# A change to a kernel

A Trainium2 kernel in Tile. Each change is traced through the code before it is run; then its result is given, and at the end why.

## The inputs

From the reference program:

~~~python
D_MODEL = 1024
BATCH = 1
SEQ = 128
DEPTH = 2
DEC_BATCH = 1
DEC_SEQ = 512
PAST_LEN = 256
GRID_W = 64
N_EVEN = (DEPTH + 1) // 2
N_ODD = DEPTH // 2
ATT_HEAD_DIM = 64
ATT_HEADS = D_MODEL // (2 * ATT_HEAD_DIM)
ATT_KV_HEADS = ATT_HEADS // 4
ATT_GROUP = ATT_HEADS // ATT_KV_HEADS
ATT_Q_DIM = ATT_HEADS * ATT_HEAD_DIM
ATT_KV_DIM = ATT_KV_HEADS * ATT_HEAD_DIM
DN_KEY_DIM = 128
DN_VAL_DIM = 128
DN_HEADS = D_MODEL // (2 * DN_VAL_DIM)
DN_QK_DIM = DN_HEADS * DN_KEY_DIM
DN_V_DIM = DN_HEADS * DN_VAL_DIM
SSM_INNER = 2 * D_MODEL
SSM_HEAD_DIM = 64
SSM_HEADS = SSM_INNER // SSM_HEAD_DIM
SSM_GROUPS = 8
SSM_STATE = 128
MLP_HIDDEN = 4 * D_MODEL
CONV_K = 3
CHUNK = 64
Q_BLOCK = 128
ROPE_THETA = 10000.0
NORM_EPS = 1e-6
DT_MIN = 0.001
DT_MAX = 0.1
EVEN_SPLITS = (ATT_Q_DIM, ATT_KV_DIM, ATT_KV_DIM, 2 * DN_QK_DIM + DN_V_DIM, DN_V_DIM, 2 * DN_HEADS, 2 * DN_HEADS)
ODD_SPLITS = (SSM_INNER, SSM_INNER + 2 * SSM_GROUPS * SSM_STATE, 2 * SSM_HEADS)
~~~

The reference program's inputs, by name, type and shape:

~~~text
x_prompt: float32 [1, 128, 1024]
x_sample: float32 [1, 512, 1024]
c: float32 [1, 1024]
cache_attn_k: float32 [1, 1, 256, 2, 64]
cache_attn_v: float32 [1, 1, 256, 2, 64]
state_delta: float32 [1, 1, 2, 4, 128, 128]
state_ssm: float32 [1, 1, 2, 32, 64, 128]
c_ctx: float32 [1024]
norm_mix_g: float32 [2, 1024]
norm_mlp_g: float32 [2, 1024]
w_mod: float32 [2, 1024, 6144]
b_mod: float32 [2, 6144]
w_mlp_in: float32 [2, 1024, 4096]
w_mlp_out: float32 [2, 4096, 1024]
w_in_even: float32 [1, 1024, 2832]
attn_q_norm_g: float32 [1, 64]
attn_k_norm_g: float32 [1, 64]
delta_conv_w: float32 [1, 3, 1536]
delta_a_log: float32 [1, 2, 4]
delta_dt_bias: float32 [1, 2, 4]
delta_norm_g: float32 [1, 128]
w_out_even: float32 [1, 1024, 1024]
w_in_odd: float32 [1, 1024, 6208]
ssm_conv_w: float32 [1, 3, 4096]
ssm_conv_b: float32 [1, 4096]
ssm_a_log: float32 [1, 2, 32]
ssm_dt_bias: float32 [1, 2, 32]
ssm_d: float32 [1, 32]
ssm_norm_g: float32 [1, 2048]
w_out_odd: float32 [1, 2048, 1024]
final_norm_g: float32 [1024]
~~~

## The kernel

This version passes the check below. Parts that the changes do not touch are left out, as marked.

~~~python
from contextlib import ExitStack, nullcontext
from itertools import islice
import numpy as np
import concourse.bacc as bacc
import concourse.bass as bass
import concourse.tile as tile
from concourse import mybir
from concourse.bass_utils import run_bass_kernel_spmd
F32 = mybir.dt.float32
F32R = mybir.dt.float32r
I32 = mybir.dt.int32
AF = mybir.ActivationFunctionType
# ... lines 13 to 16 left out
P = 128
D = 1024
KT = D // P
NCTX, NLAT = 128, 512
NTOK = NCTX + NLAT
NT = NTOK // P
EPS = 1e-6
PC = 644
HP = PC // 2
TOFF = [1] + [130 + P * i for i in range(4)]
CTX_P, LAT_P = slice(1, 129), slice(130, 642)
CTX_U, LAT_U = slice(0, 128), slice(128, 640)
HU = NTOK // 2
REUSE = "tile"
# ... lines 31 to 85 left out
def _params(i):
    cols, index, pos = [], {}, 0
    def put(key, a):
        nonlocal pos
        a = np.ascontiguousarray(a, np.float32) if a.dtype == np.float32 else a
        a = a.reshape(P, -1)
        index[key] = (pos, pos + a.shape[1])
        cols.append(a)
        pos += a.shape[1]
    def row(key, v):
        put(key, np.broadcast_to(np.asarray(v).reshape(1, -1), (P, np.asarray(v).size)))
    cond = np.stack([_fm(i["c_ctx"]), _fm(i["c"][0])], axis=2)
# ... lines 98 to 106 left out
    put("dcw", i["delta_conv_w"][0].reshape(3, 12, P).transpose(2, 1, 0))
    put("scw", i["ssm_conv_w"][0].reshape(3, 32, P).transpose(2, 1, 0))
    put("scb", _fm(i["ssm_conv_b"][0]))
    put("dg", _fm(i["delta_norm_g"][0]))
    put("dsk", _fm(np.repeat(i["ssm_d"][0], 64)))
    row("kg", np.concatenate([i["attn_k_norm_g"][0]] * 2))
    row("qg", np.concatenate([i["attn_q_norm_g"][0]] * 8))
# ... lines 114 to 117 left out
    return np.concatenate(cols, axis=1), index
def _consts():
    cols, index, pos = [], {}, 0
    def put(key, a):
        nonlocal pos
        a = np.asarray(a, np.float32).reshape(P, -1)
        index[key] = (pos, pos + a.shape[1])
        cols.append(a)
        pos += a.shape[1]
    r = np.arange(P)
    k, m = r[:, None], r[None, :]
    put("ident", np.eye(P))
    put("stat", np.full((P, 1), 1.0 / 32.0))
    put("up", k <= m)
    put("lo", k >= m)
    put("sup", k < m)
    put("slo", k > m)
    t = np.arange(NLAT)
    inv = (np.float32(10000.0) ** (-np.arange(0, 32, 2, dtype=np.float32) / np.float32(32))).astype(np.float32)
    ar = ((t // 64).astype(np.float32)[:, None] * inv).astype(np.float32)
    ac = ((t % 64).astype(np.float32)[:, None] * inv).astype(np.float32)
    c = np.concatenate([np.cos(ar), np.cos(ar), np.cos(ac), np.cos(ac)], axis=1)
    s = np.concatenate([-np.sin(ar), np.sin(ar), -np.sin(ac), np.sin(ac)], axis=1)
    put("cos", c.reshape(4, P, 64).transpose(1, 0, 2))
    put("sin", s.reshape(4, P, 64).transpose(1, 0, 2))
    small = pos
    lev = []
    for s in (1, 2, 4, 8, 16, 32):
        same = (k // (2 * s)) == (m // (2 * s))
        u = same & ((k // s) % 2 == 0) & ((m // s) % 2 == 1)
        lev.append(np.stack([u, u.T], axis=1))
    put("lev", np.stack([u.any(axis=1) for u in lev[1:]], axis=1))
    put("bm", (k // 32) == (m // 32))
    put("lvn", np.stack([-u.any(axis=2).astype(np.float32) for u in lev[1:5]], axis=1))
    compact = lambda a: np.concatenate([a[32 * i:32 * i + 32, 32 * i:32 * i + 32] for i in range(4)], axis=0)
# ... lines 153 to 158 stand in the diff
        self.turn, self.share = 0, False
        self.sqb = 2
        self.behind = None
        self.mlast = None
        self.pins = []
        self.widx, self.pidx, self.cidx, self.csmall = widx, pidx, cidx, csmall
        self.taps = taps or {}
    def tap(self, name, ap):
        if name in self.taps:
            self.nc.sync.dma_start(out=self.taps[name], in_=ap)
    def par(self, key, n=None):
        a, b = self.pidx[key]
        v = self.prm[:, a:b]
        return v if n is None else v.rearrange("p (a b) -> p a b", b=n)
    def cst(self, key):
        a, b = self.cidx[key]
        if b <= self.csmall:
            return self.con[:, a:b]
        return self.con2[:, a - self.csmall:b - self.csmall]
    def rsqrt(self, pool, out, ms, shape, post=1.0):
# ... lines 179 to 182 left out
        v.tensor_scalar(out=out.bitcast(I32), in0=i, scalar1=-1, scalar2=0x5F3759DF, op0=ALU.mult, op1=ALU.add)
        for n in range(3):
            v.tensor_tensor(out=a, in0=out, in1=out, op=ALU.mult)
            v.scalar_tensor_tensor(out=a, in0=a, scalar=-0.5, in1=ms, op0=ALU.mult, op1=ALU.mult)
            v.scalar_tensor_tensor(out=out, in0=a, scalar=1.5, in1=out, op0=ALU.add, op1=ALU.mult)
        if post != 1.0:
            v.tensor_scalar(out=out, in0=out, scalar1=post, scalar2=None, op0=ALU.mult)
    def softplus(self, out, x, e, z, q):
        nc, v = self.nc, self.nc.vector
        v.scalar_tensor_tensor(out=e, in0=x, scalar=-1.0, in1=x, op0=ALU.mult, op1=ALU.max)
        nc.scalar.activation(out=e, in_=e, func=AF.Exp, scale=-1.0)
        v.tensor_scalar(out=z, in0=e, scalar1=2.0, scalar2=None, op0=ALU.add)
# ... lines 195 to 198 left out
        for n in (13, 11, 9, 7, 5, 3):
            v.scalar_tensor_tensor(out=e, in0=e, scalar=1.0 / n, in1=q, op0=ALU.add, op1=ALU.mult)
        v.scalar_tensor_tensor(out=z, in0=e, scalar=1.0, in1=z, op0=ALU.add, op1=ALU.mult)
        v.tensor_scalar(out=e, in0=x, scalar1=0.0, scalar2=None, op0=ALU.max)
        v.scalar_tensor_tensor(out=out, in0=z, scalar=2.0, in1=e, op0=ALU.mult, op1=ALU.add)
    def wload(self, key, n, pool=None):
        t = (pool or self.raw).tile([P, KT * n if pool else 2048], F32, name="wraw", tag="wraw")
        o = self.widx[key]
        with self.tc.issue_after(self.behind.ins) if self.behind else nullcontext():
            self.nc.sync.dma_start(out=t[:, :KT * n], in_=self.io["wall"][o:o + P * KT * n].rearrange("(p x) -> p x", p=P))
        return t[:, :KT * n].rearrange("p (k c) -> p k c", c=n)
    def wpart(self, raw, c, m=P, pool=None):
        pool = pool or self.wp
        hi = pool.tile([P, KT, m], F32R, name="whi", tag="whi")
        lo = pool.tile([P, KT, m], F32R, name="wlo", tag="wlo")
        self.nc.scalar.copy(out=hi, in_=raw[:, :, c:c + m])
        self.turn += 1
        eng = self.nc.gpsimd if self.share and self.turn % 2 else self.nc.vector
        eng.tensor_tensor(out=lo, in0=raw[:, :, c:c + m], in1=hi.bitcast(F32), op=ALU.subtract)
        return hi, lo
# ... lines 219 to 221 left out
    def gemm(self, w, xs, hf, half, m=P):
        ps = self.pg.tile([P, 512], F32, name="gps", tag="g")[:m, :half]
# ... lines 224 to 236 left out
    def stage(self, keys, xs, half, evac, tail=None, side=None):
        for i in range(0, len(keys), 2):
            tiles = []
            for key in keys[i:i + 2]:
                tiles += self.wblock(key)
                if side:
                    next(side, None)
            for hf in range(2):
                for j, w in enumerate(tiles):
                    evac(2 * i + j, hf, self.gemm(w, xs, hf, half))
                if tail and i + 2 >= len(keys):
                    tail(hf)
# ... lines 249 to 255 stand in the diff
            in1=self.par(("bmod", layer))[:, m:m + n].rearrange("p (m o) -> p m o", o=1).to_broadcast([P, n, 2]), op=ALU.add)
    def mod_steps(self, todo, landing, pool=None, after=None):
        nc = self.nc
        if pool:
            sel = pool.tile([P, 2, 32], F32, name="msel")
            nc.vector.memset(sel, 0.0)
            for j in range(2):
                nc.vector.memset(sel[:, j, j:j + 1], 1.0)
        raws, n = [], 2 * len(todo)
# ... lines 265 to 268 left out
        for i in range(n + 1):
            if i < n:
# ... lines 271 to 273 left out
                nc.sync.dma_start(out=raw, in_=self.io["wall"][o:o + P * 2048].rearrange("(p x) -> p x", p=P))
                raws.append(raw.rearrange("p (k c) -> p k c", c=512))
            if i:
# ... lines 277 to 280 left out
                for k in range(0 if i % 2 else 4, 4 if i % 2 else KT):
# ... lines 282 to 284 left out
                    for j, a in enumerate(acc):
                        w = self.condst[:, k, j:j + 1]
                        if k:
                            nc.vector.scalar_tensor_tensor(out=a, in0=x, scalar=w, in1=a, op0=ALU.mult, op1=ALU.add)
                        else:
                            with self.tc.issue_after(after().ins) if i == 1 else nullcontext():
                                nc.scalar.activation(out=a, in_=x, func=AF.Copy, scale=w)
                if i % 2 == 0:
                    for j, a in enumerate(acc):
# ... lines 294 to 296 left out
    def mod_first(self, pools, gates):
        nc = self.nc
        n = 0
        for c in range(4):
# ... lines 301 to 303 left out
            for kh in range(2):
                raw = pools[n % len(pools)].tile([P, 2048], F32, name="wraw", tag="wraw")
                n += 1
                o = self.widx["mod0", c, kh]
                self.behind = nc.sync.dma_start(out=raw, in_=self.io["wall"][o:o + P * 2048].rearrange("(p x) -> p x", p=P))
                raws.append(raw.rearrange("p (k m c) -> p k m c", k=4, c=P))
            if c == 3:
                self.setup_rest()
            ps = self.pmod.tile([P, 512], F32, name="modps", tag="mod")
            for k in range(KT):
# ... lines 314 to 320 stand in the diff
            nc.vector.tensor_tensor(out=cut(self.mod[0][:, 0:16, :]), in0=t.rearrange("p (q m c) -> p q m c", q=2, c=32)[:, :, :, 0:2],
                                    in1=cut(b).to_broadcast([P, 2, 2, 2]), op=ALU.add)
    def modv(self, layer, chunk):
        return self.mod[layer][:, chunk * 8:chunk * 8 + 8, :]
    def setup(self):
        nc, tc, ctx = self.nc, self.tc, self.ctx
        pool = lambda n, b, **k: ctx.enter_context(tc.tile_pool(name=n, bufs=b, **k))
        self.cp = pool("const", 1)
        self.small = pool("small", 1)
        self.raw = pool("raw", 2)
        self.dr = pool("dr", 1, space=DRAM)
        npr = self.io["prm"].shape[1]
        self.prm = self.cp.tile([P, npr], F32, name="prm")
        self.con = self.cp.tile([P, self.csmall], F32, name="con")
        first = self.pidx["gmix", 0][1], self.cidx["stat"][1]
        self.early = ((self.prm, self.io["prm"], first[0]), (self.con, self.io["cst"][:, :self.csmall], first[1]))
        dst, src, n = self.early[0]
        nc.scalar.dma_start(out=dst[:, :n], in_=src[:, :n])
        self.ident = self.cst("ident")
# ... lines 340 to 344 left out
        t = self.small.tile([P, 16], F32, name="condt")
        nc.scalar.activation(out=t, in_=self.par("cond"), func=AF.Tanh, scale=0.5)
        nc.vector.tensor_scalar(out=t, in0=t, scalar1=1.0, scalar2=0.5, op0=ALU.add, op1=ALU.mult)
        nc.vector.tensor_tensor(out=self.condst[:, :, 0:2], in0=t.rearrange("p (a b) -> p a b", b=2), in1=self.par("cond", 2), op=ALU.mult)
    def setup_rest(self):
        nc = self.nc
        with self.tc.issue_after(self.behind.ins):
            for dst, src, n in self.early:
                nc.sync.dma_start(out=dst[:, n:], in_=src[:, n:])
        a, _ = self.pidx["dcw"]
        _, b = self.pidx["scb"]
        nc.vector.tensor_scalar(out=self.prm[:, a:b], in0=self.prm[:, a:b], scalar1=0.5, scalar2=None, op0=ALU.mult)
    def token_r(self, pool, tiles, n, hf, square=True, last=False):
# ... lines 358 to 364 left out
        else:
            ps = self.pn.tile([P, 512], F32, name="stps", tag="n")
            for k, x in enumerate(tiles):
                sq = pool.tile([P, HU], F32, name="sq", tag="sq", bufs=self.sqb)
# ... lines 369 to 374 left out
            pins.append(pin)
# ... lines 376 to 378 left out
        pc = self.pn.tile([P, 512], F32, name="stc", tag="n")
        for t, (a, b) in enumerate(cuts):
            for i, st in enumerate(sts):
                pin = nc.tensor.matmul(pc[:b - a, t:t + 1], st[:, a:b], self.cst("stat"), start=i == 0, stop=i == len(sts) - 1)
        pins.append(pin)
        ms = pool.tile([P, 3], F32, name="ms", tag="ms", bufs=2)
        r = pool.tile([P, 3], F32, name="rr", tag="rr", bufs=2)
# ... lines 386 to 397 left out
    def modulate(self, layer, gain, csh, csc, hpool, pool, padded, tiles=None, cuts=1, rbs=None):
# ... lines 399 to 406 left out
        hh, hl = tiles or [[hpool.tile([P, PC], F32R, name=n, tag=f"{n}{k}") for k in range(KT)] for n in ("hh", "hl")]
# ... lines 408 to 427 left out
    def split_into(self, h, l, src):
        self.nc.scalar.copy(out=h, in_=src)
        self.nc.vector.tensor_tensor(out=l, in0=src, in1=h.bitcast(F32), op=ALU.subtract)
    def residual(self, m, hf, ps, gate):
        x = self.xt[:, m, :]
        for dst, src, q in (((slice(0, 128), slice(0, 128), 0), (slice(128, HU), slice(128, HU), 1)), ((slice(HU, NTOK), slice(0, HU), 1),))[hf]:
            self.nc.vector.scalar_tensor_tensor(out=x[:, dst], in0=ps[:, src], scalar=gate[:, m, q:q + 1], in1=x[:, dst], op0=ALU.mult, op1=ALU.add)
    def mlp(self, layer, xs, gate, hid, tail, side=None):
        nc = self.nc
        for b in range(4):
            hh = [hid.tile([P, NTOK], F32R, name="hidh", tag=f"hidh{i}") for i in range(KT)]
# ... lines 439 to 469 left out
    def pools(self, es, *specs):
        out = []
        for name, bufs, side in specs:
            k = dict(space=PSUM) if side is None else dict(side=side)
            out.append(es.enter_context(self.tc.tile_pool(name=name, bufs=bufs, reuse_waits=REUSE, **k)))
        return out
    def even(self):
        nc, io = self.nc, self.io
# ... lines 478 to 483 left out
        with ExitStack() as e1:
# ... lines 485 to 487 left out
            with ExitStack() as e2:
# ... lines 489 to 492 left out
                with self.tc.issue_after(xload.ins):
                    dst, src, n = self.early[1]
# ... lines 495 to 506 left out
                for b, (n, c0) in enumerate(blocks):
                    hi, lo = watt[0] if b == 0 else self.wpart(self.wload(("att", b), n, wa), 0, n, wa)
                    for t in range(NT):
                        ps = self.pg.tile([P, 512], F32, name="atps", tag="g")
                        for k in range(KT):
                            for q, (x, w) in enumerate(((xs[0], hi), (xs[0], lo), (xs[1], hi))):
                                nc.tensor.matmul(ps[:, :n], x[k][:, TOFF[t]:TOFF[t] + P], w[:, k, :],
                                                 start=k == 0 and q == 0, stop=k == KT - 1 and q == 2)
                        nc.scalar.copy(out=qkv[:, t, c0:c0 + n], in_=ps[:, :n])
                self.behind = None
                self.gates(xp, self.pmod, qkv, gt)
            ev2, = self.pools(es, ("ev2", 1, "left"))
            dn = store(ev2, range(4))
            ota = [ev2.tile([P, NTOK], F32, name=f"ota{j}", tag=f"ota{j}") for j in range(4)]
            eak = ExitStack()
            ak, = self.pools(eak, ("ak", 1, "left"))
            with ExitStack() as e2:
                ap, mraw, tp, self.pg, pm, self.pmod, pat = self.pools(
# ... lines 525 to 530 left out
        with eak, ExitStack() as e1:
            cp, *sets, self.pout, psc, pat, at = self.pools(
                e1, ("con2", 1, "right"), ("pdn0", 2, None), ("pdn1", 2, None), ("pdno", 1, None), ("psc", 2, None), ("pat", 1, None), ("at", 1, "left"))
            self.con2 = cp.tile([P, io["cst"].shape[1] - self.csmall], F32, name="con2")
            nc.scalar.dma_start(out=self.con2, in_=io["cst"][:, self.csmall:])
            sets = list(zip(self.pools(e1, ("dn1", 1, "right"), ("dn0", 1, "right")), sets))
            att = self.attention(at, psc, pat, qkv, keys, ota)
            for ch in "0abcdefghi123":
                if ch in "0123":
                    self.delta_head(*sets[1 - int(ch) % 2], int(ch), dn[int(ch)], gt)
                else:
                    for _ in range(AS):
                        next(att, None)
            for _ in att:
                assert False
        hes, xes, e1 = ExitStack(), ExitStack(), ExitStack()
        hp, = self.pools(hes, ("mh0", 1, "right"))
        xp, self.wp = self.pools(xes, ("xt0", 1, "right"), ("w_m0", 5, "right"))
        self.xt = xp.tile([P, KT, NTOK], F32, name="xt")
        nc.scalar.dma_start(out=self.xt, in_=io["xt"])
        hh, hl = [], []
        for k, tags in enumerate((("dk0", "dv0"), ("dz0", "ota0"), ("dk1", "dv1"), ("dz1", "ota1"),
                                  ("dk2", "dv2"), ("dz2", "ota2"), ("ota3", "dq0"), ("dk3", "dv3"))):
            src = ota[k] if k < 4 else dn[k - 4]["o"]
            for x, tag in zip((hh, hl), tags):
                x.append(ev2.tile([P, PC if tag[1] in "qz" else NTOK], F32R, name="op", tag=tag)[:, :NTOK])
            self.split_into(hh[k], hl[k], src)
        np_, self.pn, self.pg = self.pools(e1, ("mn0", 1, "left"), ("pn1", 4, None), ("pg2", 4, None))
        xs, half = self.modulate(0, ("gmlp", 0), 3, 4, hp, np_, False)
        gate = self.modv(0, 2)
        self.stage([("oute", c) for c in range(4)], (hh, hl), HU, lambda m, hf, ps: self.residual(m, hf, ps, gate), half)
        e1.close()
        es.close()
        self.tap("x0m", self.xt)
        with ExitStack() as e1:
            np_, hid, mraw, self.pn, self.pmod, self.pg = self.pools(
                e1, ("on0", 1, "right"), ("hid0", 1, "left"), ("mraw", 2, "left"), ("pn2", 3, None), ("pmod2", 1, None), ("pg3", 4, None))
            side = self.mod_steps([(0, 10), (0, 11)] + [(1, c) for c in range(12)], mraw, hid, lambda: self.mlast)
            ys, yhalf = None, []
            def tail(hf):
                if hf == 0:
                    for _ in side:
# ... lines 573 to 578 stand in the diff
        self.tap("x0", self.xt)
        return hes, xes, xs, self.wblock(("dt",), 64)[0]
    def delta_in(self, tp, pm, h, xs, dn, mods=()):
        nc, v = self.nc, self.nc.vector
        cw = self.par("dcw", 3)
        mods = iter(mods)
        kt = tp.tile([P, PC], F32, name="kt", tag="kt")
        vt = tp.tile([P, PC], F32, name="vt", tag="vt")
        w = self.wblock(("dn", h, 0))
        list(islice(mods, 3))
# ... lines 589 to 597 left out
        ss = tp.tile([P, 2, NT], F32, name="dss", tag="dss", bufs=2)
        for t in range(NT):
            pt = pm.tile([P, 512], F32, name="kvps", tag="m")
            c = slice(TOFF[t], TOFF[t] + P)
            for i, x in enumerate((dn["q"], kt, vt)):
                nc.tensor.transpose(pt[:, i * P:(i + 1) * P], x[:, c], self.ident)
            for i in range(2):
                jk = tp.tile([P, P], F32, name="djk", tag="djk", bufs=2)
# ... lines 606 to 608 left out
        v.tensor_scalar(out=ss, in0=ss, scalar1=EPS, scalar2=None, op0=ALU.add)
        rs = tp.tile([P, 2, NT], F32, name="drs", tag="drs", bufs=2)
# ... lines 611 to 614 left out
    def gates(self, tp, pm, qkv, gt):
# ... lines 616 to 619 left out
        row = lambda key: self.par(key).rearrange("p (o a) -> p o a", o=1).to_broadcast(sh)
        nc.scalar.activation(out=x, in_=raw[:, :, 0:8], func=AF.Tanh, scale=0.5)
        for d in range(2):
            v.tensor_scalar(out=gt["beta"][:, d], in0=x[:, :, d * 4:d * 4 + 4], scalar1=0.5, scalar2=0.5, op0=ALU.mult, op1=ALU.add)
        xa = tp.tile(sh, F32, name="gxa", tag="gxa")
        v.tensor_tensor(out=xa, in0=raw[:, :, 8:16], in1=row("ddtb"), op=ALU.add)
# ... lines 626 to 628 left out
        nc.scalar.activation(out=ea, in_=self.par("dalog"), func=AF.Exp)
        v.scalar_tensor_tensor(out=g, in0=g, scalar=-1.0, in1=ea.rearrange("p (o a) -> p o a", o=1).to_broadcast(sh), op0=ALU.mult, op1=ALU.mult)
        ps = pm.tile([P, 512], F32, name="gps", tag="mod")
        n = NT * 4
        for d in range(2):
            for q, key in enumerate((("up", "lo"), ("slo", "sup"))):
                nc.tensor.matmul(ps[:, (q * 2 + d) * n:(q * 2 + d + 1) * n], self.cst(key[d]), g[:, :, d * 4:d * 4 + 4], start=True, stop=True)
        v.tensor_copy(gt["gc"].rearrange("p a b c -> p (a b c)"), ps[:, 0:2 * n])
        nc.scalar.activation(out=gt["eg"].rearrange("p a b c -> p (a b c)"), in_=ps[:, 0:2 * n], func=AF.Exp)
        nc.scalar.activation(out=gt["ek"].rearrange("p a b c -> p (a b c)"), in_=ps[:, 2 * n:4 * n], func=AF.Exp)
        v.tensor_tensor(out=gt["db"], in0=gt["beta"][:, 0], in1=gt["beta"][:, 1], op=ALU.subtract)
        v.scalar_tensor_tensor(out=gt["neg"], in0=gt["eg"], scalar=-1.0, in1=gt["beta"], op0=ALU.mult, op1=ALU.mult)
        ps = pm.tile([P, 512], F32, name="gps", tag="mod")
        nc.tensor.transpose(ps[:2 * n, :P], gt["gc"].rearrange("p a b c -> p (a b c)"), self.ident)
        rows = tp.tile([2 * n, P], F32, name="grow", tag="grow")
        nc.scalar.copy(out=rows, in_=ps[:2 * n, :P])
        self.grow = self.dr.tile([2, NT, 4, P], F32, name="growd")
        nc.scalar.dma_start(out=self.grow.rearrange("a b c p -> (a b c) p"), in_=rows)
    def delta_head(self, dn, pd, h, st_, gt):
# ... lines 648 to 651 left out
        both = lambda name: dn.tile([P, 2, NT, P], F32, name=name, tag=name)
        bank = lambda: pd.tile([P, 512], F32, name="dps", tag="d")
# ... lines 654 to 686 left out
        flat = lambda x: x.rearrange("p e t c -> p (e t c)")
# ... lines 688 to 707 left out
        g.tensor_tensor(out=qk0, in0=dt, in1=bc5(self.cst("up")), op=ALU.mult)
        g.tensor_tensor(out=dt, in0=dt, in1=bc5(self.cst("lo")), op=ALU.mult)
# ... lines 710 to 723 left out
        def mixed(x, t, l):
            n = 1 << l
            y = x[:, 0, t, :]
            step = x[:, 1, t, :].offset - y.offset
# ... lines 728 to 740 left out
        for l in range(1, 5):
            py = bank()
# ... lines 743 to 770 left out
        for d in range(2):
            a, b = hv[d], hv[1 - d]
            py = bank()
# ... lines 774 to 812 left out
                po = self.pout.tile([P, 512], F32, name="ops", tag="o")
# ... lines 814 to 853 left out
    def att_prep(self, at, ak, pat, qkv):
        nc, v, g = self.nc, self.nc.vector, self.nc.gpsimd
        io = self.io
        a, _ = self.pidx["kg"]
# ... lines 858 to 911 left out
    def attention(self, at, psc, pacc, qkv, keys, ota):
        nc, v, g = self.nc, self.nc.vector, self.nc.gpsimd
        kst, vc, sel = keys
        bank = lambda: psc.tile([P, 512], F32, name="scps", tag="sc")
        halves = lambda ap: ap.rearrange("p (a b) -> p a b", a=2)
        ones = self.ones32[:, 0:1].to_broadcast([P, 64])
        scale = 64.0 ** -0.5
# ... lines 919 to 970 left out
        def back(kv, pr, qs, nm, qm):
# ... lines 972 to 984 left out
            sc = bank()
# ... lines 986 to 988 left out
            nc.scalar.activation(out=p[:, :256], in_=sc[:, :256], func=AF.Exp, scale=scale)
# ... lines 990 to 998 left out
            sums = []
            for i in range(2):
                ps = []
                for c in range(1, 7):
                    sc = bank()
                    weights(sc, i, c * P, LAT_U)
                    p = slot()
                    nc.scalar.activation(out=p, in_=sc, func=AF.Exp, scale=scale)
# ... lines 1007 to 1009 left out
                    elif c == 2:
                        sums.append(at.tile([P, 512], F32, name="asum", tag=f"asum{i}"))
                        g.tensor_tensor(out=sums[i], in0=first, in1=p, op=ALU.add)
                    else:
                        (v if (kv + pr == 2 and i) or c == 3 else g).tensor_tensor(out=sums[i], in0=sums[i], in1=p, op=ALU.add)
                    yield
            sc = bank()
            for t in range(4):
                for i in range(2):
                    nc.tensor.matmul(sc[:, t * 2 + i:t * 2 + i + 1], sums[i][:, t * P:(t + 1) * P], ones[:, 0:1], start=True, stop=True)
            r = at.tile([P, 8], F32, name="ar", tag="ar")
            v.reciprocal(out=r, in_=sc[:, 0:8])
            sc = bank()
            for t in range(4):
                for i in range(2):
                    nc.tensor.matmul(sc[rows[i], t * P:(t + 1) * P], r[:, t * 2 + i:t * 2 + i + 1].to_broadcast([P, 64]), self.ident, start=True, stop=True)
            nc.scalar.copy(out=sums[0], in_=sc)
            v.tensor_tensor(out=o[:, LAT_U], in0=acc, in1=sums[0], op=ALU.mult)
            yield
        pairs = [(kv, pr) for kv in range(2) for pr in range(2)]
        cur = []
        yield from front(*pairs[0], cur)
        for n, pair in enumerate(pairs):
            nxt = []
            ahead = front(*pairs[n + 1], nxt) if n < 3 else iter(())
            for i, _ in enumerate(back(*pair, *cur)):
                yield
                if i % 2 == 0:
                    next(ahead, None)
            for _ in ahead:
                yield
            cur = nxt
    def odd(self, hes, xes, xs, wdt):
        nc = self.nc
        yes = ExitStack()
        yp, = self.pools(yes, ("yt", 1, "left"))
        yt = [yp.tile([P, NTOK], F32, name=f"yt{j}", tag=f"yt{j}") for j in range(16)]
        ysq = yp.tile([P, NTOK], F32, name="ysq")
# ... lines 1048 to 1055 stand in the diff
            dtT = yt[15][:64]
            nc.scalar.copy(out=dtT[:, CTX_U], in_=pdt[:, CTX_P])
            nc.scalar.copy(out=dtT[:, 128:320], in_=pdt[:, 130:HP])
            nc.scalar.copy(out=dtT[:, 320:640], in_=self.gemm(wdt, xs, 1, HP, 64)[:, :HU])
            xes.close()
            sp, = self.pools(e1, ("ss", 1, "left"))
            self.ssd(sp, dp, xs, yt, ysq, dtT, first)
        self.share = False
        hes.close()
        xes = ExitStack()
        self.wp, xp, op = self.pools(xes, ("w_m1", WB, "right"), ("xt1", 1, "right"), ("yo", 1, "right"))
        with ExitStack() as e1:
            self.pn, self.pg, np_, rp = self.pools(e1, ("pn3", 4, None), ("pg5", 4, None), ("on1", 1, "right"), ("orb", 1, "right"))
            sq = [np_.tile([P, NTOK], F32, name="ysq", tag=f"ysq{j}") for j in range(2)]
            block = lambda c: [self.wload(("outo", c, kh), 256) for kh in range(2)]
            parts = lambda raw, j: [self.wpart(r, j * P) for r in raw]
# ... lines 1072 to 1074 left out
            hh = [op.tile([P, NTOK], F32R, name="yh", tag=f"yh{k}") for k in range(2 * KT)]
            hl = []
            gss = self.par("gssm")
            for k, y in enumerate(yt):
                if k == 4:
                    first.append(self.wpart(raw[1], 0))
                    for j in range(2):
                        nc.scalar.activation(out=sq[j], in_=yt[14 + j], func=AF.Square)
                pool, tag = (yp, f"yt{k - 1}") if k else (op, "yl")
                hl.append(pool.tile([P, NTOK], F32R, name="yl", tag=tag))
                if k < 14:
                    nc.scalar.copy(out=hh[k], in_=y)
                    (nc.gpsimd if k in (3,6,9,12) else nc.vector).tensor_tensor(out=hl[k], in0=y, in1=hh[k].bitcast(F32), op=ALU.subtract)
                else:
                    sc = gss[:, k:k + 1]
                    nc.scalar.activation(out=hh[k], in_=y, func=AF.Copy, scale=sc)
                    nc.vector.scalar_tensor_tensor(out=hl[k], in0=y, scalar=sc, in1=hh[k].bitcast(F32), op0=ALU.mult, op1=ALU.subtract)
# ... lines 1092 to 1094 left out
            for c in range(4):
                if c:
                    raw = block(c)
                    first = parts(raw, 0)
                tiles = [first, parts(raw, 1)]
                self.share = False
                if c == 0:
                    self.xt = xp.tile([P, KT, NTOK], F32, name="xt")
                    nc.sync.dma_start(out=self.xt, in_=self.xd)
                    xs, half = self.modulate(1, ("gmlp", 1), 3, 4, None, np_, False, (hh[:KT], hh[KT:]))
                for hf in range(2):
                    for j, w in enumerate(tiles):
                        t = rp.tile([P, HU], F32, name="ot", tag="ot", bufs=2)
                        nc.vector.tensor_tensor(out=t, in0=self.gemm(w, (hh, hl), hf, HU), in1=rb[hf], op=ALU.mult)
                        self.residual(2 * c + j, hf, t, gate)
                    if c == 3:
                        half(hf)
        yes.close()
        self.tap("x1m", self.xt)
        with ExitStack() as e1:
            np_, hid, self.pn, self.pg = self.pools(
                e1, ("fin", 1, "left"), ("hid1", 1, "left"), ("pn4", 4, None), ("pg6", 4, None))
            self.mlp(1, xs, self.modv(1, 5), hid, lambda hf: self.final(np_, hf))
        xes.close()
# ... lines 1119 to 1130 stand in the diff
        row = lambda ap: ap.rearrange("p (o a) -> p o a", o=1).to_broadcast(sh)
        v.tensor_tensor(out=x, in0=pt[:, :320].rearrange("p (a b) -> p a b", b=64), in1=row(self.par("sdtb")), op=ALU.add)
        self.softplus(dt, x, e, z, q)
        ea = work[1][:, 320:384]
        nc.scalar.activation(out=ea, in_=self.par("salog"), func=AF.Exp)
        v.scalar_tensor_tensor(out=x, in0=dt, scalar=-1.0, in1=row(ea), op0=ALU.mult, op1=ALU.mult)
        for key, dst in ((("up", "lo"), af), (("slo", "sup"), wx)):
            pa = bank()
            for d in range(2):
                nc.tensor.matmul(pa[:, d * 160:(d + 1) * 160], self.cst(key[d]), x[:, :, d * 32:d * 32 + 32], start=True, stop=True)
            for d in range(2):
                src = pa[:, d * 160:(d + 1) * 160].rearrange("p (a b) -> p a b", b=32)
                if dst is af:
                    v.tensor_copy(af[:, :, d * 32:d * 32 + 32], src)
                else:
                    nc.scalar.activation(out=wx[:, :, d * 32:d * 32 + 32], in_=src, func=AF.Exp)
        v.tensor_tensor(out=wx, in0=wx, in1=dt, op=ALU.mult)
        aff = sp.tile([P, PC], F32, name="afT", tag="cb", bufs=2)[:64, :NTOK]
        pb = bank()
        for t in range(1, NT):
            nc.tensor.transpose(pb[:64, (t - 1) * P:t * P], af[:, t, :], self.ident)
        nc.scalar.copy(out=aff[:, P:NTOK], in_=pb[:64, :])
# ... lines 1153 to 1159 stand in the diff
        yield
    def ssd(self, sp, dp, xs, yt, ysq, dtT, first):
        nc, v, g_ = self.nc, self.nc.vector, self.nc.gpsimd
        steps = self.ssd_dt(dp, sp, dtT)
        dt, af, wx, da, scr = next(steps)
        cw = self.par("scw", 3)
        cb_ = self.par("scb")
        dsk = self.par("dsk")
        io = self.io
        def zpart(g, out):
            for w in self.wblock(("sz", g)):
                out.append(sp.tile([P, PC], F32, name="sz", tag="sz", bufs=2))
                self.silu2(sp, out[-1], w, xs)
                yield
        def gate(g, j, z):
            y = yt[2 * g + j]
            for d, s in ((CTX_U, CTX_P), (LAT_U, LAT_P)):
# ... lines 1177 to 1179 left out
            if g or j:
                nc.scalar.activation(out=z[:, :NTOK], in_=y, func=AF.Square)
                g_.tensor_tensor(out=ysq, in0=ysq, in1=z[:, :NTOK], op=ALU.add)
            else:
                nc.scalar.activation(out=ysq, in_=y, func=AF.Square)
            nc.scalar.activation(out=y, in_=y, func=AF.Copy, scale=self.par("gssm")[:, 2 * g + j:2 * g + j + 1])
        def conv(g, out):
            xk = sp.tile([P, NT, 3 * P], F32, name="xk", tag="xk", bufs=2)
            out.append(xk)
            for i, tile in enumerate((2 * g, 2 * g + 1, 16 + g, 24 + g)):
# ... lines 1190 to 1194 left out
                o = sp.tile([P, PC], F32, name="so", tag="so" if i < 2 else f"so{i}", bufs=2)
                self.conv_silu(sp, o, w[i % 2], xs, cw[:, tile, :], cb_[:, tile:tile + 1], pre)
                if i < 2:
                    for d, s in ((CTX_U, CTX_P), (LAT_U, LAT_P)):
                        nc.scalar.activation(out=yt[tile][:, d], in_=o[:, s], func=AF.Copy, scale=dsk[:, tile:tile + 1])
                else:
                    out.append(o)
                if i < 3:
                    for a, b in ((1, 5), (0, 1)):
                        pt = self.ps_x.tile([P, 512], F32, name="xkps", tag="x")
                        for t in range(a, b):
                            nc.tensor.transpose(pt[:, (t - a) * P:(t - a + 1) * P], o[:, TOFF[t]:TOFF[t] + P], self.ident)
                        nc.scalar.copy(out=xk[:, a:b, i * P:(i + 1) * P], in_=pt[:, :(b - a) * P].rearrange("p (a b) -> p a b", b=P))
                yield
        def both(g):
            zs = []
            for j, _ in enumerate(zpart(g, zs)):
# ... lines 1212 to 1214 left out
        for _ in conv(0, cur):
            pass
        next(steps)
        for g in range(8):
            nxt = []
            scan = self.ssd_group(sp, g, *cur, dt, af, wx, da, scr, yt)
            last = []
            rest = [conv(g + 1, nxt)] if g < 7 else []
            rest += [both(j) for j in GATES[g]] + ([zpart(7, last)] if g == 7 else [])
            rest = (None for it in rest for _ in it)
            for i, _ in enumerate(scan):
                if i in STEPS:
                    next(rest, None)
            for _ in rest:
                pass
            cur = nxt
        for j in range(2):
            gate(7, j, last[j])
    def ssd_group(self, sp, g, xk, BT, CT, dt, af, wx, da, scr, yt):
# ... lines 1234 to 1245 stand in the diff
        for d in range(2):
# ... lines 1247 to 1258 stand in the diff
            for d in range(2):
                s = flat(S[d][order[d][n + 1]])
# ... lines 1261 to 1308 stand in the diff
        rb = self.token_r(pool, [self.xt[:, k, :] for k in range(KT)], D, hf, last=hf == 1)
        for k in range(KT):
            o = self.xt[:, k, c]
            self.nc.vector.scalar_tensor_tensor(out=o, in0=o, scalar=gf[:, k:k + 1], in1=rb, op0=ALU.mult, op1=ALU.mult)
            (self.nc.sync if k % 2 else self.nc.scalar).dma_start(out=self.io["o_y"][:, k, c], in_=o)
    def run(self):
        self.setup()
        self.odd(*self.even())
_OUT = {
    "o_y": (P, KT, NTOK), "o_k": (P, P), "o_v": (P, P), "o_sd": (2, 4, P, P), "o_ss": (2, 8, 256, P),
}
def prepare(i):
    x = np.concatenate([i["x_prompt"][0], i["x_sample"][0]], axis=0)
    wall, widx = _stream(i)
# ... lines 1323 to 1329 stand in the diff
        "sd": i["state_delta"][0, 0],
        "ss": i["state_ssm"][0, 0].reshape(2, 8, 256, P).transpose(0, 1, 3, 2),
    }
    return {k: np.ascontiguousarray(v) for k, v in arrays.items()}, (widx, pidx, cidx, csmall)
def build(nc, tc, io, idx, taps=None):
    with ExitStack() as ctx:
        Prog(nc, tc, ctx, io, *idx, taps=taps).run()
def kernel(**inputs):
    arrays, idx = prepare({k: np.asarray(v) for k, v in inputs.items()})
    nc = bacc.Bacc("TRN2", target_bir_lowering=False, num_devices=1)
    io = {k: nc.dram_tensor(k, v.shape, mybir.dt.from_np(v.dtype), kind="ExternalInput").ap() for k, v in arrays.items()}
    io.update({k: nc.dram_tensor(k, s, F32, kind="ExternalOutput").ap() for k, s in _OUT.items()})
    with tile.TileContext(nc, schedule_with_timeline_sim=True) as tc:
        build(nc, tc, io, idx)
    r = run_bass_kernel_spmd(nc, [arrays], core_ids=[0]).results[0]
    y = r["o_y"].transpose(1, 0, 2).reshape(D, NTOK).T
    return (
        np.ascontiguousarray(y[None, :NCTX]), np.ascontiguousarray(y[None, NCTX:]),
        r["o_k"].reshape(1, 1, NCTX, 2, 64), r["o_v"].reshape(1, 1, NCTX, 2, 64),
        r["o_sd"].reshape(1, 1, 2, 4, P, P), r["o_ss"].reshape(1, 1, 2, 32, 64, P),
    )
~~~

## The check

Each version is built for the chip and then run in the instruction-level simulator with its race detector on. The run must end, and the outputs must be finite and agree with the reference within bounds. A version can fail by a data race, a semaphore race, a deadlock, NaN or inf, wrong values, a read of memory that it has not written, or a refusal by the build. The simulator fills memory that was never written with NaN and refuses most reads of bytes that still belong to an earlier tile. Tile gives a tile its slot at its first write; tiles of one tag take their slots in the order in which the code first writes them, while other ready work may be reordered; a deadlock over slots is found when the kernel is built.

## Change 1, to the kernel above

~~~diff
--- before.py
+++ after.py
@@ -153,6 +153,13 @@
     put("lv0", np.stack([-compact(lev[0][:, d].astype(np.float32)) for d in range(2)], axis=1))
     put("idc", compact(np.eye(P)))
     return np.concatenate(cols, axis=1), index, small
+def _exponents():
+    z = np.zeros((8, 16, 640), np.float32)
+    for h in range(4):
+        for q in (8, 12):
+            z[:, q + h, h * P:(h + 1) * P] = -1.0
+    z[:, 0:8, 512:] = 1.0
+    return z.reshape(P, 640)
 class Prog:
     def __init__(self, nc, tc, ctx, io, widx, pidx, cidx, csmall, taps=None):
         self.nc, self.tc, self.ctx, self.io = nc, tc, ctx, io
@@ -249,7 +256,7 @@
     def mod_out(self, layer, m, ps):
         nc = self.nc
         n = ps.shape[1] // 32
-        t = self.small.tile([P, 512], F32, name="modt", tag="modt")[:, :32 * n]
+        t = self.small.tile([P, P], F32, name="modt", tag="modt")[:, :32 * n]
         nc.vector.transpose(out=t, in_=ps)
         nc.vector.tensor_tensor(
             out=self.mod[layer][:, m:m + n, :], in0=t.rearrange("p (m c) -> p m c", c=32)[:, :, 0:2],
@@ -314,7 +321,7 @@
                 for r in range(4):
                     nc.tensor.matmul(ps[32 * r:32 * r + 32, :P], self.condst[:, k, :], raws[k // 4][:, k % 4, :, 32 * r:32 * r + 32],
                                      start=k == 0, stop=k == KT - 1)
-            t = self.small.tile([P, 512], F32, name="modt", tag="modt")[:, :P]
+            t = self.small.tile([P, P], F32, name="modt", tag="modt")[:, :P]
             nc.vector.transpose(out=t, in_=ps[:, :P])
             cut = lambda ap: ap.rearrange("p (q m) o -> p q m o", q=2)[:, :, 2 * c:2 * c + 2]
             b = self.par(("bmod", 0))[:, 0:16].rearrange("p (m o) -> p m o", o=1)
@@ -573,6 +580,10 @@
                         pass
                     yhalf.append(self.modulate(1, ("gmix", 1), 0, 1, None, np_, True, xs)[1])
                 yhalf[0](hf)
+            self.expo = self.dr.tile([NT, 2, 8, 16, 640], F32, name="expo")
+            for t in range(NT):
+                for d in range(2):
+                    nc.scalar.dma_start(out=self.expo[t, d].rearrange("g k c -> (g k) c"), in_=io["zt"])
             self.mlp(0, xs, self.modv(0, 5), hid, tail, side)
             self.xd = self.dr.tile([P, KT, NTOK], F32, name="xd")
             nc.scalar.dma_start(out=self.xd, in_=self.xt)
@@ -1048,8 +1059,8 @@
         self.share = True
         with ExitStack() as e1:
             dp, self.wp = self.pools(e1, ("sdt", 1, "left"), ("w_o1", 2, "left"))
-            self.ps_x, self.ps_c, self.ps_s, self.ps_y, self.pg = self.pools(
-                e1, ("px", 1, None), ("pc", 1, None), ("pst", 1, None), ("py", 2, None), ("pg4", 3, None))
+            self.ps_x, self.ps_y, self.ps_d, self.pg = self.pools(
+                e1, ("px", 2, None), ("py", 1, None), ("pd", 1, None), ("pg4", 3, None))
             w = self.wblock(("sx", 0))
             pdt = self.gemm(wdt, xs, 0, HP, 64)
             first = [(x, self.gemm(x, xs, 0, HP)) for x in w]
@@ -1119,12 +1130,12 @@
     def ssd_dt(self, dp, sp, dtT):
         nc, v = self.nc, self.nc.vector
         sh = [P, NT, 64]
-        bank = lambda: self.ps_y.tile([P, 512], F32, name="dtps", tag="y")
+        bank = lambda: self.ps_x.tile([P, 512], F32, name="dtps", tag="x")
         pt = bank()
         for t in range(NT):
             nc.tensor.transpose(pt[:, t * 64:(t + 1) * 64], dtT[:, t * P:(t + 1) * P], self.ident[:64, :64])
         dt, af, wx, da = (dp.tile(sh, F32, name=n) for n in ("dtv", "af", "wx", "da"))
-        scr = self.dr.tile([NT, 2, 8, 4, P], F32, name="afs")
+        scr = self.dr.tile([64, NTOK], F32, name="afs")
         yield dt, af, wx, da, scr
         work = [sp.tile([P, 2, 4, P], F32, name="dtw", tag="E", bufs=2).rearrange("p a b c -> p (a b c)") for _ in range(2)]
         e, z, q, x = (work[i // 3][:, i % 3 * 320:i % 3 * 320 + 320].rearrange("p (a b) -> p a b", b=64) for i in range(4))
@@ -1153,7 +1164,21 @@
         pb = bank()
         nc.tensor.transpose(pb[:64, 0:P], af[:, 0, :], self.ident)
         v.tensor_copy(aff[:, 0:P], pb[:64, 0:P])
-        nc.scalar.dma_start(out=scr.rearrange("t d g h p -> (d g h) t p"), in_=aff.rearrange("r (t p) -> r t p", p=P))
+        nc.scalar.dma_start(out=scr, in_=aff)
+        parts = [sp.tile([P, PC], F32R, name="afp", tag="so", bufs=2)[:64, :NTOK] for _ in range(2)]
+        self.split_into(*parts, aff)
+        scp = self.dr.tile([2, 2, 8, 4, NT, P], F32, name="afp")
+        for q in range(2):
+            (nc.sync if q else nc.scalar).dma_start(out=scp[q].rearrange("d g h t p -> (d g h) (t p)"), in_=parts[q].bitcast(F32))
+        for q in range(2):
+            eng = nc.sync if q else nc.scalar
+            for d in range(2):
+                for g in range(8):
+                    base = self.expo[0, d, g, q * 4, 0:P]
+                    tstep, kstep = 2 * 8 * 16 * 640, 640
+                    for off, hstep in ((0, kstep + P), (8 * kstep + 512, kstep)):
+                        dst = bass.AP(base.tensor, base.offset + off, [[hstep, 4], [tstep, NT], [1, P]])
+                        eng.dma_start(out=dst, in_=scp[q, d, g])
         pa = bank()
         nc.tensor.matmul(pa[:, :NT * 64], self.ones32[:, 0:1].to_broadcast([P, P]), x.rearrange("p a b -> p (a b)"), start=True, stop=True)
         nc.scalar.activation(out=da.rearrange("p a b -> p (a b)"), in_=pa[:, :NT * 64], func=AF.Exp)
@@ -1234,12 +1259,13 @@
         nc, v, g_ = self.nc, self.nc.vector, self.nc.gpsimd
         io = self.io
         hd = lambda d, hh: d * 32 + g * 4 + hh
-        up, lo = self.cst("up"), self.cst("lo")
+        both = self.con[:, self.cidx["up"][0]:self.cidx["lo"][1]].rearrange("p (d c) -> p d c", d=2)
         heads = lambda src, t, d: src[:, t, hd(d, 0):hd(d, 0) + 4].rearrange("p (h o) -> p h o", o=1)
         flat = lambda ap: ap.rearrange("p h e -> p (h e)")
-        def weighted(t, d):
-            o = sp.tile([P, 4, 64], F32, name="xw", tag="xw", bufs=6)
-            g_.tensor_tensor(out=o, in0=xk[:, t, 0:256].rearrange("p (h e) -> p h e", e=64), in1=heads(wx, t, d).to_broadcast([P, 4, 64]), op=ALU.mult)
+        bank = lambda name: self.ps_x.tile([P, 512], F32, name=name, tag="x")
+        def weighted(t, d, by, tag, n):
+            o = sp.tile([P, 4, 64], F32, name=tag, tag=tag, bufs=n)
+            g_.tensor_tensor(out=o, in0=xk[:, t, 0:256].rearrange("p (h e) -> p h e", e=64), in1=heads(by, t, d).to_broadcast([P, 4, 64]), op=ALU.mult)
             return flat(o)
         order = ((1, 2, 3, 4), (4, 3, 2, 1))
         S = [[None] * NT for _ in range(2)]
@@ -1247,12 +1273,29 @@
             for t in order[d]:
                 S[d][t] = sp.tile([P, 4, 64], F32, name="S", tag=f"S{d}{t}", bufs=1)
             nc.scalar.dma_start(out=flat(S[d][order[d][0]]), in_=io["ss"][d, g])
-        xw = [[weighted(order[d][n], d) for d in range(2)] for n in range(3)]
+        Q = {}
+        def sums(pr):
+            for d in range(2):
+                q = Q[d, pr] = sp.tile([P, NLAT], F32, name="Q", tag=f"Q{d}", bufs=1)
+                r = hd(d, 2 * pr)
+                for i in range(2):
+                    nc.sync.dma_start(out=q[64 * i:64 * i + 64], in_=scr[r + i:r + i + 1, P:NTOK].to_broadcast([64, NLAT]))
+        sums(0)
+        ops = []
+        for t in range(NT):
+            z = sp.tile([64, 640], F32R, name="ex", tag="ex", bufs=2)
+            for d in range(2):
+                nc.sync.dma_start(out=z[32 * d:32 * d + 16].bitcast(F32), in_=self.expo[t, d, g])
+            ops.append(z)
+        step = lambda n: [weighted(order[d][n], d, wx, "xw", 4) for d in range(2)]
+        xw = step(0)
         yield
         for n in range(3):
-            ps = self.ps_s.tile([P, 512], F32, name="stps", tag="s")
+            ps = bank("stps")
             for d in range(2):
-                nc.tensor.matmul(ps[:, d * 256:(d + 1) * 256], xk[:, order[d][n], 2 * P:3 * P], xw[n][d], start=True, stop=True)
+                nc.tensor.matmul(ps[:, d * 256:(d + 1) * 256], xk[:, order[d][n], 2 * P:3 * P], xw[d], start=True, stop=True)
+            if n < 2:
+                xw = step(n + 1)
             for d in range(2):
                 p, t = order[d][n:n + 2]
                 g_.tensor_tensor(out=S[d][t], in0=S[d][p], in1=heads(da, p, d).to_broadcast([P, 4, 64]), op=ALU.mult)
@@ -1261,48 +1304,53 @@
                 v.tensor_tensor(out=s, in0=s, in1=ps[:, d * 256:(d + 1) * 256], op=ALU.add)
             yield
         for d in range(2):
-            xw = weighted(0, d)
-            ps = self.ps_s.tile([P, 512], F32, name="fsps", tag="s")
+            xw = weighted(0, d, wx, "xw", 4)
+            ps = bank("fsps")
             for pr in range(2):
                 nc.tensor.matmul(ps[:, pr * P:(pr + 1) * P], xw[:, pr * P:(pr + 1) * P], xk[:, 0, 2 * P:3 * P], start=True, stop=True)
-            fs = sp.tile([P, 2, P], F32, name="fs", tag="fs", bufs=1)
+            fs = sp.tile([P, 2, P], F32, name="fs", tag="xw", bufs=4)
             nc.scalar.copy(out=fs.rearrange("p a b -> p (a b)"), in_=ps[:, 0:256])
             nc.scalar.dma_start(out=io["o_ss"][d, g].rearrange("(a p) n -> p a n", p=P), in_=fs)
+        def earlier(pr):
+            for d in range(2):
+                q = Q[d, pr]
+                nc.scalar.activation(out=q, in_=q, func=AF.Exp)
+                ps = bank("offps")
+                for t in range(1, NT):
+                    nc.tensor.matmul(ps[:, (t - 1) * P:t * P], flat(S[d][t])[:, pr * P:(pr + 1) * P], CT[:, TOFF[t]:TOFF[t] + P], start=True, stop=True)
+                v.tensor_tensor(out=q, in0=q, in1=ps, op=ALU.mult)
+            g_.tensor_tensor(out=Q[0, pr], in0=Q[0, pr], in1=Q[1, pr], op=ALU.add)
+            y = yt[2 * g + pr][:, LAT_U]
+            g_.tensor_tensor(out=y, in0=y, in1=Q[0, pr], op=ALU.add)
         for t in range(NT):
             tc0 = TOFF[t]
-            pc = self.ps_c.tile([P, 512], F32, name="cbps", tag="c")
+            pd = self.ps_d.tile([P, 2, 512], F32, name="exps", tag="d")
+            for d in range(2):
+                z = ops[t][32 * d:32 * d + 16]
+                nc.tensor.matmul(pd[:, d], z[:, 512:640], z[:, 0:512], start=True, stop=True)
+            pc = bank("cbps")
             nc.tensor.matmul(pc[:, 0:P], BT[:, tc0:tc0 + P], CT[:, tc0:tc0 + P], start=True, stop=True)
+            E = sp.tile([P, 2, 4, P], F32, name="E", tag="E", bufs=2)
+            nc.scalar.activation(out=E.rearrange("p a h i -> p (a h i)"), in_=pd.rearrange("p a c -> p (a c)"), func=AF.Exp)
             cbf = sp.tile([P, 2, P], F32, name="cbf", tag="cbf", bufs=2)
-            v.tensor_tensor(out=cbf[:, 0], in0=pc[:, 0:P], in1=up, op=ALU.mult)
-            v.tensor_tensor(out=cbf[:, 1], in0=pc[:, 0:P], in1=lo, op=ALU.mult)
-            bc = sp.tile([P, 2, 4, P], F32, name="bc", tag="bc", bufs=2)
-            nc.scalar.dma_start(out=bc, in_=scr[t, :, g].rearrange("(o d) h i -> o d h i", o=1).to_broadcast([P, 2, 4, P]))
-            E = sp.tile([P, 2, 4, P], F32, name="E", tag="E", bufs=2)
-            g_.tensor_tensor(out=E[:, 1], in0=bc[:, 1], in1=heads(af, t, 1).to_broadcast([P, 4, P]), op=ALU.subtract)
-            for hh in range(4):
-                v.scalar_tensor_tensor(out=E[:, 0, hh, :], in0=bc[:, 0, hh, :], scalar=af[:, t, hd(0, hh):hd(0, hh) + 1], in1=E[:, 1, hh, :], op0=ALU.subtract, op1=ALU.min)
-            nc.scalar.activation(out=E[:, 0], in_=E[:, 0], func=AF.Exp)
-            g_.tensor_tensor(out=E[:, 1], in0=cbf[:, 0:1, :].to_broadcast([P, 4, P]), in1=heads(dt, t, 0).to_broadcast([P, 4, P]), op=ALU.mult)
-            for hh in range(4):
-                v.scalar_tensor_tensor(out=E[:, 1, hh, :], in0=cbf[:, 1, :], scalar=dt[:, t, hd(1, hh):hd(1, hh) + 1], in1=E[:, 1, hh, :], op0=ALU.mult, op1=ALU.add)
-            v.tensor_tensor(out=E[:, 0], in0=E[:, 0], in1=E[:, 1], op=ALU.mult)
-            if t:
-                bcf = bc.rearrange("p a h i -> p (a h) i")
-                nc.scalar.activation(out=bcf, in_=bcf, func=AF.Exp)
-                v.tensor_tensor(out=bcf, in0=bcf, in1=CT[:, tc0:tc0 + P].rearrange("p (o i) -> p o i", o=1).to_broadcast([P, 8, P]), op=ALU.mult)
+            v.tensor_tensor(out=cbf, in0=pc[:, 0:P].rearrange("p (o c) -> p o c", o=1).to_broadcast([P, 2, P]), in1=both, op=ALU.mult)
+            xd = [weighted(t, d, dt, "xd", 4) for d in range(2)]
+            for d in range(2):
+                v.scalar_tensor_tensor(out=E[:, d], in0=E[:, d], scalar=1.0, in1=cbf[:, d:d + 1, :].to_broadcast([P, 4, P]), op0=ALU.min, op1=ALU.mult)
             yield
             py = self.ps_y.tile([P, 512], F32, name="yps", tag="y")
             for pr in range(2):
-                terms = [(flat(S[d][t]), bc[:, d]) for d in range(2)] if t else []
-                terms.append((xk[:, t, 0:256], E[:, 0]))
-                for n, (a, b) in enumerate(terms):
+                for d in range(2):
                     for q in range(2):
                         hh = pr * 2 + q
-                        nc.tensor.matmul(py[q * 64:q * 64 + 64, pr * P:(pr + 1) * P], a[:, hh * 64:hh * 64 + 64], b[:, hh, :],
-                                         start=n == 0, stop=n == len(terms) - 1)
+                        nc.tensor.matmul(py[q * 64:q * 64 + 64, pr * P:(pr + 1) * P], xd[d][:, hh * 64:hh * 64 + 64], E[:, d, hh, :], start=d == 0, stop=d == 1)
             for pr in range(2):
                 y = yt[2 * g + pr][:, t * P:(t + 1) * P]
                 v.tensor_tensor(out=y, in0=y, in1=py[:, pr * P:(pr + 1) * P], op=ALU.add)
+            if t in (1, 2):
+                earlier(t - 1)
+                if t == 1:
+                    sums(1)
     def final(self, pool, hf):
         gf = self.par("gfin")
         c = slice(hf * HU, (hf + 1) * HU)
@@ -1323,7 +1371,7 @@
     prm, pidx = _params(i)
     cst, cidx, csmall = _consts()
     arrays = {
-        "wall": wall, "prm": prm, "cst": cst,
+        "wall": wall, "prm": prm, "cst": cst, "zt": _exponents(),
         "xt": x.T.reshape(KT, P, NTOK).transpose(1, 0, 2),
         "ck": i["cache_attn_k"][0, 0].reshape(256, P),
         "cv": i["cache_attn_v"][0, 0].reshape(256, P),
~~~

### Trace

1. Hunks in order.
- `_exponents`: new input `zt` [128, 640], rows (g k), 16 rows per group.
- `modt` shrinks from [P, 512] to [P, P], twice.
- `even`: DRAM tile `expo` [5,2,8,16,640], ten DMAs from `zt`.
- `odd`: PSUM pools become px 2, py 1, pd 1, pg4 3; pc and pst go.
- `ssd_dt`: banks move to tag "x"; `scr` becomes [64, 640]; `parts` on tag "so"; DRAM `scp`; 64 scatter DMAs into `expo` through hand-built patterns.
- `ssd_group`: `both` mask; `weighted` with tags xw (4) and xd (4); tiles Q0, Q1 (bufs 1), ex (bufs 2, F32R); `earlier`; exponent matmuls into `pd`; `bc` removed; `fs` on tag xw.
- `prepare`: adds `zt`.

2. PSUM. px 2 + py 1 + pd [P,2,512] fp32 = 2 banks + pg4 3 = 8 banks. It fits exactly. Each `pd[:, d]` is 512 columns, one bank. The two matmuls use row tiles 0 and 32 (`ops[t][32*d:32*d+16]`) and write different banks, so the row-tile collision in the Trainium skill, "PSUM — Partial Sum Buffer", is not met.

3. `modt`. `mod_first` uses `[:, :P]`, which fits. `mod_out` needs `32 * n <= 128`, so `ps` of at most 128 columns. Its callers are left out.

4. Tag "x" in `ssd_dt`, two slots. `pt` is written before the first yield and read only at `v.tensor_tensor(out=x, in0=pt[:, :320]...)`, after `conv(0, cur)`. Meanwhile six `xkps` tiles of tag "x" pass; each is freed by its own copy, and they cycle through the second slot. After the yield `pt` is read first, then `pa`, `pa`, `pb`, `pb`, `pa` each have readers that need no later "x" tile. No cycle forms.

5. Tag "so", bufs 2. In `conv(0)` the tiles i=0,1 are read by the yt copies and transposes and then freed; i=2,3 use so2 and so3. `parts` take both slots, and the DMAs to `scp` free them before `conv(1)` needs one. `aff` is on tag "cb" and both `split_into` and the `scr` DMA only read it.

6. Scatter addresses. tstep = 2·8·16·640 = 163840, the t stride. With off 0, row q·4+h gets columns h·128..h·128+127, for t 0..4: the hi part in rows 0–3, the lo part in rows 4–7. With off 8·640+512 the destination is row 8+q·4+h, columns 512..639. The last element for t=4, d=1, g=7, q=1, h=3 is row 15, column 639, the end of the tensor. The source `scp[q,d,g]` is [4,5,128], the same order h, t, p. No element is named twice within a DMA, and different DMAs are disjoint.

7. Product. out[m, h·128+i] = Σ_k z[k,512+m]·z[k,h·128+i]. Rows 0–7 have 1 on the left and af_h[i] on the right; rows 8–15 have af_h[m] on the left and −1 in block h. The result is af_h[i] − af_h[m], as the old `bc − af`. All other entries come from `zt`, zero or constant, so no byte of `expo` is unwritten.

8. Ordering on `expo`. The template DMAs, the scatters and the `ex` loads all touch one tile. The patterns are built from `base.tensor`, the tile's own tensor, so its access history covers them. The template is written in `even`, the scatters later, the loads after that in program order.

9. F32R. `z` is an F32R tile filled through `.bitcast(F32)`, so the HWDGE DMA does no cast, which the Trainium skill, "DMA: Bandwidth & Descriptors", reserves for GpSimd. The hi and lo parts were produced into F32R tiles, and ±1 and 0 are exact. Whether the builder wants an F32R matmul operand written by a rounding instruction, the Trainium skill does not say. This stays an open risk of refusal. Partitions 16–31 and 48–63 of `z` are unwritten and never read.

10. Tag "ex", bufs 2, five tiles. Loads t=0,1 get slots; t=2 waits for the two `pd` matmuls of t=0, which need only `ops[0]` and the `pd` slot. t=3 waits on t=1's matmuls, which need Exp of t=0 and an E slot. These loads sit on the sync queue, which also carries `wload` and `sums(1)`. Tile places an instruction only once its slot is there and may reorder other work, so weight loads for `conv(g+1)` are not held behind them by program order. Writes are in order t=0..4.

11. Tags Q0, Q1, bufs 1. `sums(0)` writes Q[·,0]; `earlier(0)` at t=1 finishes with them, needing S, CT and an "x" bank; `sums(1)` follows, and `earlier(1)` at t=2 reads it. The next group's `sums(0)` waits on that. Rows: r = d·32+g·4+2pr+i ≤ 63; columns 128..639 hold t=1..4. Partitions 64i.. match head 2pr+i of `flat(S)[:, pr*P:(pr+1)*P]`. `Q` takes exp(af) ≤ 1 times S·C, as the old `bcf` term did. `ps` is the only PSUM input.

12. Tag xw, bufs 4. step(0) takes two, n=0 matmuls read them, step(1) two more, step(2) reuses the first two. Then xw, fs, xw, fs, each 1 KiB per partition, each freed by its matmul or DMA. Tag xd: two per t, read after the yield by `py`; the interleaved work uses neither tag. `pc` is consumed before the yield. Both rotations close.

13. Exp overflow. The old code took `min` before `Exp`: `op1=ALU.min` and then `activation(out=E[:, 0], ..., func=AF.Exp)`. The new code runs `Exp` on all of `pd` and clamps afterwards with `op0=ALU.min`. `af` is a cumulative sum over 128 tokens of −dt·exp(salog). On the masked side of the diagonal af[i] − af[m] is positive, up to the whole chunk sum. fp32 exp overflows near 88.7, that is a mean dt·A of about 0.7 per token. The constants give DT_MAX = 0.1; the range of `salog` and the spread of the projected dt input are not printed. A head with dt near 0.1 needs A of about 7 to overflow, and with 64 head-directions and five chunks that is plausible. Then `E` holds +inf between the two instructions. min(inf, 1) = 1 and the mask gives 0, so outputs stay finite, but inf has turned up on the way.

14. Remaining values. On the kept side the difference is ≤ 0 and the clamp is inert; the diagonal gives about 1 in both directions, as before. dt moves onto `xd` by source token m, equal to the old per-partition scalar. `both` spans "up" and "lo", adjacent in `con`. In `py`, start at d=0 for q=0,1 covers partitions 0–63 and 64–127, separate quadrants, each group closed before the next pr starts. SBUF: `bc` 8 KiB, `fs` 1 KiB and 2 KiB of xw leave; Q 4 KiB, ex 5 KiB, xd 4 KiB arrive, with `modt` 1.5 KiB smaller. The total cannot be formed.

15. Weighing. Slots, banks, addresses and algebra close. The open faults are a possible refusal (step 9, space), resting on unprinted builder behaviour, and the unclamped `Exp` of step 13, visible in the printed lines and independent of schedule once the decay is large enough. The forecast is an inf in `E` at the first group with a fast-decaying head; a pass follows if the inputs stay below 88 or the intermediate inf is tolerated.

Verdict before the run: it produces NaN or inf (chance of passing: 42 in 100).

### Result

The version produced NaN or inf.

~~~text
NonfiniteError: dt.float32@exps_11477_set:[[1024, 128], [1, 1024]]_acted has 5560 nonfinite elements, 4.241943359375%
~~~

## Trying a fix

Step 13 found it. `exps` is `pd`: 128 partitions by 1024 elements, and the suffix `_acted` marks its `Exp` result. 5560 of 131072 is 4.24 per cent. The exponent must be capped at 0 before `Exp`; `op0=ALU.min` afterwards comes too late.

~~~diff
--- before.py
+++ after.py
@@ -1332,5 +1332,7 @@
             nc.tensor.matmul(pc[:, 0:P], BT[:, tc0:tc0 + P], CT[:, tc0:tc0 + P], start=True, stop=True)
             E = sp.tile([P, 2, 4, P], F32, name="E", tag="E", bufs=2)
-            nc.scalar.activation(out=E.rearrange("p a h i -> p (a h i)"), in_=pd.rearrange("p a c -> p (a c)"), func=AF.Exp)
+            ef = E.rearrange("p a h i -> p (a h i)")
+            v.tensor_scalar(out=ef, in0=pd.rearrange("p a c -> p (a c)"), scalar1=0.0, scalar2=None, op0=ALU.min)
+            nc.scalar.activation(out=ef, in_=ef, func=AF.Exp)
             cbf = sp.tile([P, 2, P], F32, name="cbf", tag="cbf", bufs=2)
             v.tensor_tensor(out=cbf, in0=pc[:, 0:P].rearrange("p (o c) -> p o c", o=1).to_broadcast([P, 2, P]), in1=both, op=ALU.mult)
~~~

VectorE caps the finite `pd` values at 0 on the way to `E`, so `Exp` returns at most 1. Kept entries are at or below 0 up to rounding, and masked ones are still multiplied by 0. No tile or bank is added, and `pd` is freed by the cap. The clamp at 1.0 stays, now inert. What remains is what this stop hid: ordering of the hand-built scatter patterns on `expo`, and values in the later `Q` path. Chance of passing: 82 in 100.

The patched version passed the check.

The run confirms that capping before `Exp` removes the nonfinite result, and that nothing behind it fails the check, the `expo` scatters and the `Q` path included; the patched version was not run on a chip. The patch cures the fault. It gives up a direct `Exp` from `pd`: VectorE makes one more pass over 1024 elements per partition, and `Exp` waits for it. The later `op0=ALU.min` could go, since it is now redundant.

## Why change 1 failed

The deciding rule, that a nonfinite result of an activation fails the run even where a later instruction would remove it, comes from the message. The original kernel was protected by `op1=ALU.min`, placed before `Exp`: it took the smaller of the two directions' differences, and that one is never positive.

By the code, min(inf, 1) times a zero mask is 0, so the outputs would likely stay finite on a chip (not run). The Trainium skill, "ScalarE: Activation LUTs", gives exp's results for infinite inputs; for large finite ones it says that exp overflows far positive.

The trace in hindsight. Step 13 decided it. Its size of the decay was a guess, since the range of `salog` is not printed; the message bears out the overflow. Step 3 rested on left-out callers of `mod_out`, and steps 8, 10 and 14 on builder behaviour or an unformed space total. The build succeeded, which settles the refusal doubts of steps 9 and 14 and the slot questions of steps 4, 10, 11 and 12. The patched version keeps the bitcast-filled F32R `z` and the hand-built `expo` patterns, so the check accepts both; on a chip they are not run.

To carry over. When a change moves a clamp or causal mask from before an `Exp` to after it, compute the largest argument on the masked side, here a difference of cumulative sums over 128 tokens, and compare it with the fp32 limit near 88.7.
